# RG-LRU channel loop: forward and backward sums and last-state copies moved from VectorE to GpSimd for the first three trips

A Trainium2 kernel in raw Bass, reviewed for correctness before it was run.

## The reference

~~~python
import jax, jax.numpy as jnp
from jax import lax
import numpy as np
D_MODEL = 1024
BATCH = 1
SEQ = 128
DEPTH = 1
DEC_BATCH = 1
DEC_SEQ = 512
PAST_LEN = 128
GRID_W = 64
D_RNN = D_MODEL
RNN_HEADS = 16
RNN_BLOCK = D_RNN // RNN_HEADS
RG_CONV_W = 4
RG_C = 8.0
D_CONV = D_MODEL
CONV_K = 31
N_EXPERTS = 16
EC_CAPACITY = 2
D_FF_E = 2 * D_MODEL
D_IN = D_RNN + 2 * D_CONV + 2 * D_MODEL
EPS = 1e-6
kernel_name = 'hybrid_rglru_conformer_ecmoe_diffusion_step'
def rmsnorm(x, g):
    xf = x.astype(jnp.float32)
    y = xf * lax.rsqrt(jnp.mean(xf * xf, axis=-1, keepdims=True) + EPS)
    return (y * g.astype(jnp.float32)).astype(x.dtype)
def layernorm(x, g, b):
    xf = x.astype(jnp.float32)
    mu = jnp.mean(xf, axis=-1, keepdims=True)
    var = jnp.mean(jnp.square(xf - mu), axis=-1, keepdims=True)
    y = (xf - mu) * lax.rsqrt(var + EPS)
    return (y * g.astype(jnp.float32) + b.astype(jnp.float32)).astype(x.dtype)
def dwconv_seq(u, w, b, pad_l, pad_r):
    C = u.shape[-1]
    y = lax.conv_general_dilated(u, w[:, None, :].astype(u.dtype), window_strides=(1,),
                                 padding=[(pad_l, pad_r)],
                                 dimension_numbers=('NWC', 'WIO', 'NWC'),
                                 feature_group_count=C)
    return y + b.astype(u.dtype)
def dwconv_grid_vertical(u, w, b):
    B, L, C = u.shape
    rows = L // GRID_W
    ug = u.reshape(B, rows, GRID_W, C)
    y = lax.conv_general_dilated(ug, w[:, None, None, :].astype(u.dtype), window_strides=(1, 1),
                                 padding=[(CONV_K // 2, CONV_K // 2), (0, 0)],
                                 dimension_numbers=('NHWC', 'HWIO', 'NHWC'),
                                 feature_group_count=C)
    return y.reshape(B, L, C) + b.astype(u.dtype)
def _lru_combine(left, right):
    a1, b1 = left
    a2, b2 = right
    return a1 * a2, a2 * b1 + b2
def rglru_direction(xc, gate_w, gate_b, lam, h0, reverse):
    B, L, R = xc.shape
    xh = xc.reshape(B, L, RNN_HEADS, RNN_BLOCK)
    gates = jnp.einsum('blhi,ghij->gblhj', xh, gate_w.astype(jnp.float32)).reshape(2, B, L, R)
    gates = gates + gate_b.astype(jnp.float32)[:, None, None, :]
    r = jax.nn.sigmoid(gates[0])
    i = jax.nn.sigmoid(gates[1])
    log_a = -RG_C * r * jax.nn.softplus(-lam.astype(jnp.float32))
    a = jnp.exp(log_a)
    bterm = jnp.sqrt(-jnp.expm1(2.0 * log_a)) * (i * xc)
    a_cum, h_zero = lax.associative_scan(_lru_combine, (a, bterm), reverse=reverse, axis=1)
    h = a_cum * h0[:, None, :] + h_zero
    h_last = h[:, 0] if reverse else h[:, -1]
    return h, h_last
def rglru_branch(xr, h0_f, h0_b, conv_w, conv_b, gate_w, gate_b, lam):
    pad_l = RG_CONV_W // 2
    xc = dwconv_seq(xr, conv_w, conv_b, pad_l, RG_CONV_W - 1 - pad_l).astype(jnp.float32)
    h_f, last_f = rglru_direction(xc, gate_w[0], gate_b[0], lam[0], h0_f.astype(jnp.float32), False)
    h_b, last_b = rglru_direction(xc, gate_w[1], gate_b[1], lam[1], h0_b.astype(jnp.float32), True)
    return (h_f + h_b).astype(xr.dtype), last_f, last_b
def conformer_branch(xv, xg, grid, dw_w, dw_b, ln_g, ln_b):
    u = xv * jax.nn.sigmoid(xg)
    if grid:
        u = dwconv_grid_vertical(u, dw_w, dw_b)
    else:
        u = dwconv_seq(u, dw_w, dw_b, CONV_K // 2, CONV_K // 2)
    return jax.nn.silu(layernorm(u, ln_g, ln_b))
def ec_moe(v, w_router, w_e1, w_e3, w_e2):
    B, n, D = v.shape
    cap = EC_CAPACITY * n // N_EXPERTS
    affin = jax.nn.softmax((v @ w_router).astype(jnp.float32), axis=-1)
    g, idx = lax.top_k(jnp.swapaxes(affin, 1, 2), cap)
    xe = jax.vmap(lambda xb, ib: xb[ib])(v, idx)
    hdn = jax.nn.silu(jnp.einsum('becd,edf->becf', xe, w_e1)) * jnp.einsum('becd,edf->becf', xe, w_e3)
    ye = jnp.einsum('becf,efd->becd', hdn, w_e2) * g[..., None].astype(v.dtype)
    out = jax.vmap(lambda ib, yb: jnp.zeros((n, D), yb.dtype).at[ib.reshape(-1)].add(yb.reshape(-1, D)))(idx, ye)
    return out
def trunk_layer(x, mod, h0_f, h0_b, grid, norm1_g, norm2_g, w_in, rnn_conv_w, rnn_conv_b,
                rnn_gate_w, rnn_gate_b, rnn_lambda, w_rnn_out, conv_dw_w, conv_dw_b,
                conv_ln_g, conv_ln_b, w_conv_out, w_out, w_router, w_e1, w_e3, w_e2):
    sh1, sc1, g1, sh2, sc2, g2 = jnp.split(mod[:, None, :].astype(x.dtype), 6, axis=-1)
    u = rmsnorm(x, norm1_g) * (1 + sc1) + sh1
    z = u @ w_in
    xr, xv, xg, ga, gb = jnp.split(z, [D_RNN, D_RNN + D_CONV, D_RNN + 2 * D_CONV,
                                      D_RNN + 2 * D_CONV + D_MODEL], axis=-1)
    y_a, last_f, last_b = rglru_branch(xr, h0_f, h0_b, rnn_conv_w, rnn_conv_b,
                                       rnn_gate_w, rnn_gate_b, rnn_lambda)
    y_b = conformer_branch(xv, xg, grid, conv_dw_w, conv_dw_b, conv_ln_g, conv_ln_b)
    merged = jax.nn.sigmoid(ga) * (y_a @ w_rnn_out) + jax.nn.sigmoid(gb) * (y_b @ w_conv_out)
    x = x + g1 * (merged @ w_out)
    v = rmsnorm(x, norm2_g) * (1 + sc2) + sh2
    x = x + g2 * ec_moe(v, w_router, w_e1, w_e3, w_e2)
    return x, last_f, last_b
def setup_inputs(seed: int = 0) -> dict:
    key = jax.random.key(seed)
    ks = jax.random.split(key, 32)
    f32 = jnp.float32
    nrm = lambda k, shape, s: jax.random.normal(k, shape, f32) * s
    u = jax.random.uniform(ks[12], (DEPTH, 2, D_RNN), f32, minval=0.9, maxval=0.999)
    a0 = u ** (1.0 / RG_C)
    lam = jnp.log(a0) - jnp.log1p(-a0)
    return {
        'x_prompt': nrm(ks[0], (BATCH, SEQ, D_MODEL), 1.0),
        'x_sample': nrm(ks[1], (DEC_BATCH, DEC_SEQ, D_MODEL), 1.0),
        'state_rglru': nrm(ks[2], (DEC_BATCH, DEPTH, 2, D_RNN), 0.5),
        'c': nrm(ks[3], (DEC_BATCH, D_MODEL), 1.0),
        'c_ctx': nrm(ks[4], (D_MODEL,), 1.0),
        'norm1_g': 1.0 + nrm(ks[5], (DEPTH, D_MODEL), 0.02),
        'norm2_g': 1.0 + nrm(ks[6], (DEPTH, D_MODEL), 0.02),
        'w_mod': nrm(ks[7], (DEPTH, D_MODEL, 6 * D_MODEL), 0.5 * D_MODEL ** -0.5),
        'b_mod': nrm(ks[8], (DEPTH, 6 * D_MODEL), 0.01),
        'w_in': nrm(ks[9], (DEPTH, D_MODEL, D_IN), D_MODEL ** -0.5),
        'rnn_conv_w': nrm(ks[10], (DEPTH, RG_CONV_W, D_RNN), RG_CONV_W ** -0.5),
        'rnn_conv_b': nrm(ks[11], (DEPTH, D_RNN), 0.01),
        'rnn_gate_w': nrm(ks[13], (DEPTH, 2, 2, RNN_HEADS, RNN_BLOCK, RNN_BLOCK), RNN_BLOCK ** -0.5),
        'rnn_gate_b': nrm(ks[14], (DEPTH, 2, 2, D_RNN), 0.01),
        'rnn_lambda': lam,
        'w_rnn_out': nrm(ks[15], (DEPTH, D_RNN, D_MODEL), D_RNN ** -0.5),
        'conv_dw_w': nrm(ks[16], (DEPTH, CONV_K, D_CONV), CONV_K ** -0.5),
        'conv_dw_b': nrm(ks[17], (DEPTH, D_CONV), 0.01),
        'conv_ln_g': 1.0 + nrm(ks[18], (DEPTH, D_CONV), 0.02),
        'conv_ln_b': nrm(ks[19], (DEPTH, D_CONV), 0.01),
        'w_conv_out': nrm(ks[20], (DEPTH, D_CONV, D_MODEL), D_CONV ** -0.5),
        'w_out': nrm(ks[21], (DEPTH, D_MODEL, D_MODEL), D_MODEL ** -0.5),
        'w_router': nrm(ks[22], (DEPTH, D_MODEL, N_EXPERTS), D_MODEL ** -0.5),
        'w_e1': nrm(ks[23], (DEPTH, N_EXPERTS, D_MODEL, D_FF_E), D_MODEL ** -0.5),
        'w_e3': nrm(ks[24], (DEPTH, N_EXPERTS, D_MODEL, D_FF_E), D_MODEL ** -0.5),
        'w_e2': nrm(ks[25], (DEPTH, N_EXPERTS, D_FF_E, D_MODEL), D_FF_E ** -0.5),
        'final_norm_g': 1.0 + nrm(ks[26], (D_MODEL,), 0.02),
    }
def reference(x_prompt, x_sample, state_rglru, c, c_ctx, norm1_g, norm2_g, w_mod, b_mod, w_in,
              rnn_conv_w, rnn_conv_b, rnn_gate_w, rnn_gate_b, rnn_lambda, w_rnn_out,
              conv_dw_w, conv_dw_b, conv_ln_g, conv_ln_b, w_conv_out, w_out, w_router,
              w_e1, w_e3, w_e2, final_norm_g):
    x = x_prompt
    bp = x.shape[0]
    zeros_h = jnp.zeros((bp, D_RNN), jnp.float32)
    ctx_states = []
    for l in range(DEPTH):
        lp = (norm1_g[l], norm2_g[l], w_in[l], rnn_conv_w[l], rnn_conv_b[l], rnn_gate_w[l],
              rnn_gate_b[l], rnn_lambda[l], w_rnn_out[l], conv_dw_w[l], conv_dw_b[l],
              conv_ln_g[l], conv_ln_b[l], w_conv_out[l], w_out[l], w_router[l],
              w_e1[l], w_e3[l], w_e2[l])
        mod_ctx = jax.nn.silu(c_ctx)[None, :] @ w_mod[l] + b_mod[l]
        x, last_f, last_b = trunk_layer(x, mod_ctx, zeros_h, zeros_h, False, *lp)
        ctx_states.append(jnp.stack([last_f, last_b], axis=1).astype(x_prompt.dtype))
    y_prompt = rmsnorm(x, final_norm_g)
    new_state_rglru = jnp.stack(ctx_states, axis=1)
    x = x_sample
    for l in range(DEPTH):
        lp = (norm1_g[l], norm2_g[l], w_in[l], rnn_conv_w[l], rnn_conv_b[l], rnn_gate_w[l],
              rnn_gate_b[l], rnn_lambda[l], w_rnn_out[l], conv_dw_w[l], conv_dw_b[l],
              conv_ln_g[l], conv_ln_b[l], w_conv_out[l], w_out[l], w_router[l],
              w_e1[l], w_e3[l], w_e2[l])
        mod = jax.nn.silu(c) @ w_mod[l] + b_mod[l]
        x, _, _ = trunk_layer(x, mod, state_rglru[:, l, 0], state_rglru[:, l, 1], True, *lp)
    y_sample = rmsnorm(x, final_norm_g)
    return (y_prompt, y_sample, new_state_rglru)
_drawn_inputs = setup_inputs
def setup_inputs(seed=0):
    import zlib
    import numpy as np
    out = dict(_drawn_inputs(seed))
    spreads = {}
    factors = {'norm1_g': 5.482,
     'norm2_g': 8.0,
     'rnn_gate_b': 8.0,
     'conv_dw_b': 8.0,
     'conv_ln_g': 8.0,
     'conv_ln_b': 8.0,
     'final_norm_g': 2.781}
    for name, (base, spread) in spreads.items():
        noise = np.random.default_rng([zlib.crc32(name.encode()), seed]).standard_normal(out[name].shape)
        drawn = base * np.exp(spread * noise) if base else spread * noise
        out[name] = __import__('jax').numpy.asarray(drawn.astype(out[name].dtype))
    for name, factor in factors.items():
        out[name] = (out[name] * factor).astype(out[name].dtype)
    return out
~~~

## The kernel before

This version passed the check below.

Parts that the change does not touch are left out, as marked.

~~~python
from contextlib import ExitStack
import concourse.bass as bass
from concourse import mybir
P = 128
D = 1024
KD = D // P
NP, NS = 128, 512
N = NP + NS
NT = N // P
HALF = N // 2
GRID_W = 64
GRID_H = NS // GRID_W
TAPS4 = 4
TAPS31 = 31
MID = TAPS31 // 2
E = 16
FF = 2 * D
KF = FF // P
CAP_P = 2 * NP // E
CAP_S = 2 * NS // E
CAP = CAP_S + CAP_P
DIN = 5 * D
EPS = 1e-6
RG_C = 8.0
R_LATE, R_PROMPT = 32, 64
S0 = NP + 3
LX = 644
LXP = LX + TAPS4
ALU = mybir.AluOpType
ACT = mybir.ActivationFunctionType
AX = mybir.AxisListType
# ... lines 32 to 35 left out
G_STATE, G_RCB, G_CDB, G_RCW, G_GB, G_LAM, G_CDW, G_NLAM = 0, 2, 3, 4, 8, 12, 14, 45
NG = 47
NCOLS = C_TAB + 8 * NG
SLOT = 4096
NSLOT = 6
WA_OFF = 0
TEMPS = 2 * SLOT
GATE_BANKS = (4, 0, 6, 2)
MOE_SLOTS = [0, 1, 2, 3, 4, 5]
MOD_BUFS = 7
MOD_BANKS = (4, 5, 4)
# ... lines 47 to 73 left out
def trunk_layer(nc, a):
# ... lines 75 to 87 left out
    mod_rows = nc.dram_tensor("mod_rows", [2, 6 * D], F32, kind="Internal").ap()
    xn_dram = nc.dram_tensor("xn_dram", [N, D], F32, kind="Internal").ap()
    acc_dram = nc.dram_tensor("acc_dram", [N, D], F32, kind="Internal").ap()
    with ExitStack() as ctx:
        place = {}
        def sb(name, shape, dt=F32):
            place[name] = -(-nc.sbuf_base // 32) * 32
            return ctx.enter_context(nc.sbuf_tensor(name, shape, dt))
        def rounded(name, under, at, *shape):
            return nc.alloc_sbuf_tensor_at(name, [P, *shape], F32R, offset=place[under] + 4 * at)
        def sem(name):
            return ctx.enter_context(nc.semaphore(name))
# ... lines 100 to 138 left out
        ps = ctx.enter_context(nc.psum_tensor("ps", [P, 8, 512], F32))
# ... lines 140 to 236 left out
        ut_prompt = sem("ut_prompt")
        wa_loaded = [sem(f"wa_loaded{k}") for k in range(3)]
        gw_loaded = sem("gw_loaded")
        xr_done = sem("xr_done")
        xv_done = sem("xv_done")
        xg_done = sem("xg_done")
        gate_done = sem("gate_done")
        xr_copied = sem("xr_copied")
        cur_ready = sem("cur_ready")
        taps_ready = sem("taps_ready")
        tap0_ready = sem("tap0_ready")
        xc_ready = sem("xc_ready")
        xg_sig = sem("xg_sig")
        glu_ready = sem("glu_ready")
        gate_sig = sem("gate_sig")
        decay_sq = sem("decay_sq")
        in_sq = sem("in_sq")
        in_root = sem("in_root")
        ix_ready = sem("ix_ready")
        conv_done = sem("conv_done")
        cv_copied = sem("cv_copied")
        lru_done = sem("lru_done")
        last_turned = sem("last_turned")
        last_ready = sem("last_ready")
        state_stored = sem("state_stored")
        ln_summed = sem("ln_summed")
        ln_centred = sem("ln_centred")
        ln_squared = sem("ln_squared")
        ln_folded = sem("ln_folded")
        ln_sq_summed = sem("ln_sq_summed")
        ln_var = sem("ln_var")
        ln_root = sem("ln_root")
        ln_scaled = sem("ln_scaled")
        a_hi_ready = sem("a_hi_ready")
        a_split = sem("a_split")
        x_reloaded = sem("x_reloaded")
        piece_loaded = [sem(f"piece_loaded{n}") for n in range(4)]
        piece_hi = sem("piece_hi")
        piece_split = sem("piece_split")
        piece_used = sem("piece_used")
        tile_done = sem("tile_done")
        gate_ready = sem("gate_ready")
        m_ready = sem("m_ready")
# ... lines 280 to 348 left out
        GROUPS = [(w_in, 3 * D), (w_in, 3 * D + 512), (w_ro, 0), (w_ro, 512),
                  (w_in, 4 * D), (w_co, 0), (w_in, 4 * D + 512), (w_co, 512), (w_out, 0), (w_out, 512)]
        GATES, MERGES = (0, 1, 4, 6), (2, 3, 5, 7)
        BANKS = [0, 1, 2, 3, 4, 7]
# ... lines 353 to 373 left out
        def _(eng):
# ... lines 375 to 379 left out
            def load_a(i, kind):
                eng.dma_start(wa(kind), w_in[:, :, bass.ds(i * 256 + kind * D, 256)]).then_inc(wa_loaded[kind], 16)
            def load_gates(i):
                for t in range(2):
# ... lines 384 to 387 left out
            for t in range(NT):
                eng.dma_start(xr[:, t, :], x_prompt if t == 0 else x_sample[t - 1]).then_inc(x_loaded, 16)
            for n in range(2 * KD):
                load_mod(n)
# ... lines 392 to 407 left out
            for q in range(36):
                if q < 4:
                    eng.wait_ge(xg_done if q >= 2 else xv_done, 8)
                else:
                    piece_done(eng, q - 4)
# ... lines 413 to 419 left out
                for t in {32: (0,), 33: (1,), 34: (2,), 35: (3, 4)}.get(q, ()):
                    eng.dma_start(xr[:, t, :], x_prompt if t == 0 else x_sample[t - 1]).then_inc(x_reloaded, 16)
                if q == 12:
                    eng.wait_ge(last_ready, 1)
# ... lines 424 to 445 left out
            with eng.Fori(0, E - 1) as i:
                for n in range(12):
# ... lines 448 to 452 left out
                    else:
                        src = w_e2_rows[:, bass.ds(e * 4 + (m - 8), 1), :, :].rearrange("p q k f -> p (q k) f")
                    product_done(eng, i, n)
                    eng.dma_start(chunk(m), src).then_inc(w_loaded[MOE_SLOTS[m % NSLOT]], 16)
# ... lines 457 to 462 left out
            for t in range(NT):
                eng.wait_ge(out_ready, t + 1)
                eng.dma_start(a["y_prompt"][0] if t == 0 else a["y_sample"][0].rearrange("(t p) d -> t p d", p=P)[t - 1],
                              xr[:, t, :]).then_inc(out_stored, 16)
            eng.wait_ge(out_stored, 16 * NT)
            eng.wait_ge(state_stored, 16)
        @block.gpsimd
        def _(eng):
# ... lines 471 to 482 left out
            def rows_of(v):
                return v.rearrange("(r p) -> r p", p=P)
            vec_in(C_BMOD, 0, rows_of(a["b_mod"][0]))
            vec_in(C_N1, 0, rows_of(a["norm1_g"][0]))
            vec_in(C_N2, 0, rows_of(a["norm2_g"][0]))
            vec_in(C_LNG, 0, rows_of(a["conv_ln_g"][0]))
            vec_in(C_LNB, 0, rows_of(a["conv_ln_b"][0]))
            vec_in(C_TAB, 0, a["state_rglru"][0, 0].rearrange("s (r p) -> (s r) p", p=P))
            vec_in(C_TAB + 8 * G_RCB, 0, rows_of(a["rnn_conv_b"][0]))
            vec_in(C_TAB + 8 * G_CDB, 0, rows_of(a["conv_dw_b"][0]))
            vec_in(0, 1, a["rnn_conv_w"][0].rearrange("s (r p) -> (s r) p", p=P))
            vec_in(32, 1, a["rnn_gate_b"][0].rearrange("s g (r p) -> (s g r) p", p=P))
            vec_in(64, 1, a["rnn_lambda"][0].rearrange("s (r p) -> (s r) p", p=P))
            taps = a["conv_dw_w"][0].rearrange("s (r p) -> (s r) p", p=P)
            vec_in(0, 2, taps[0:P])
            vec_in(0, 3, taps[P:8 * TAPS31])
            for i in range(3):
                eng.wait_ge(mod_row_ready, i + 1)
                for s in range(2):
                    eng.dma_start(mod_rows[s, i * (2 * D):(i + 1) * (2 * D)].rearrange("(j c) -> j c", j=4), mod_sums[i][s:P:32, :])\
                        .then_inc(mod_row_stored, 16)
            with eng.Fori(0, 4) as i:
                for n in range(4):
                    t, d = n // 2, n % 2
                    eng.wait_ge(gate_sig, i * 8 + (2 * n + 2))
                    eng.wait_ge(xc_ready, i * 2 + (t + 1))
                    eng.tensor_tensor(lr_i[:, t, d, :], lr_i[:, t, d, :], xc[:, t, :], ALU.mult).then_inc(ix_ready, 1)
                for t in range(2):
                    eng.wait_ge(conv_done, i * 2 + (t + 1))
                    eng.tensor_copy(cu[:, bass.ds(i * 2 + t, 1), :], cv[:, t:t + 1, :]).then_inc(cv_copied, 1)
            eng.wait_ge(gate_done, 4 * 8)
            eng.memset(packed, 0.0).then_inc(groups_cleared, 1)
            eng.wait_ge(groups_cleared, 1)
            eng.memset(idx_off[0:R_LATE, :], float(NP)).then_inc(groups_cleared, 1)
            eng.wait_ge(groups_cleared, 2)
            eng.memset(idx_off[R_LATE:R_PROMPT, :], float(NP + NS // 2)).then_inc(groups_cleared, 1)
            eng.wait_ge(groups_cleared, 3)
            eng.memset(idx_off[R_PROMPT:96, :], 0.0).then_inc(groups_cleared, 1)
            eng.wait_ge(groups_cleared, 4)
            eng.memset(soft_groups[:, :, 0:2, :], 0.0).then_inc(groups_cleared, 1)
            eng.wait_ge(groups_cleared, 5)
            eng.memset(soft_groups[:, :, 2, :], -1.0).then_inc(groups_cleared, 1)
            def gather(col):
                step.did(eng.tensor_copy(idx_g[:, :], idx_t[:, bass.ds(col, 1)]))
                step.wait()
                eng.indirect_dma_start(out=xe, out_offset=None, in_=xn_dram,
                                       in_offset=bass.IndirectOffsetOnAxis(ap=idx_g[:, 0:1], axis=0))\
                    .then_inc(xe_loaded, 16)
            eng.wait_ge(idx_ready, 3)
            eng.wait_ge(rows_stored, 16 * 2 * NT)
            eng.indirect_dma_start(out=xe, out_offset=None, in_=xn_dram,
                                   in_offset=bass.IndirectOffsetOnAxis(ap=idx_t[:, 0:1], axis=0)).then_inc(xe_loaded, 16)
            step.restart()
            with eng.Fori(0, E) as i:
                eng.wait_ge(xe_turned, i + 2)
                eng.wait_ge(xe_loaded, i * 16 + 16)
                gather(i + 1)
                step.did(eng.tensor_copy(idx_s[:, :], idx_t[:, bass.ds(i, 1)]))
                step.wait()
                eng.wait_ge(ye_ready, i + 1)
                eng.indirect_dma_start(out=acc_dram, out_offset=bass.IndirectOffsetOnAxis(ap=idx_s[:, 0:1], axis=0),
                                       in_=ye, in_offset=None, compute_op=ALU.add).then_inc(scattered, 16)
                step.restart()
                eng.wait_ge(scattered, i * 16 + 16)
        @block.scalar
        def _(eng):
# ... lines 549 to 586 left out
            eng.wait_ge(consts_ready, 4)
            def a_high(i, kind, first=False):
                eng.wait_ge(wa_loaded[kind], i * 16 + 16)
                if kind == 2:
# ... lines 591 to 594 left out
            def copy_xr(i):
                for t in range(2):
                    eng.wait_ge(xr_done, i * 2 + (t + 1))
                    b = 2 * t
                    eng.activation(xpad[:, t, 2:2 + NP], ps[:, b, 0:NP], ACT.Copy)
                    eng.activation(xpad[:, t, S0 + 2:S0 + 2 + HALF - NP], ps[:, b, NP:HALF], ACT.Copy)
                    eng.activation(xpad[:, t, S0 + 2 + HALF - NP:S0 + 2 + NS], ps[:, b + 1, 0:HALF], ACT.Copy)\
                        .then_inc(xr_copied, 1)
            def piece_high(q):
                eng.wait_ge(piece_loaded[q % 4], 16 * (q // 4 + 1))
                if q < 4:
                    eng.wait_ge(xr_done if q < 2 else xg_done, 8)
                else:
                    piece_done(eng, q - 4)
                eng.activation(b_hi[q % 4][:, :, :], b_raw[:, q % 4, :, :], ACT.Copy).then_inc(piece_hi, 1)
            def gates_of(g):
                n = GATES.index(g)
                for t in range(NT):
                    eng.wait_ge(tile_done, NT * g + t + 1)
                    if n >= 2:
                        eng.wait_ge(m_ready, NT * (0, 2)[n - 2] + t + 1)
                    eng.activation((gate_rows2 if g == 1 else gate_rows)[t], ps[:, tile_bank(NT * g + t), :], ACT.Sigmoid)\
                        .then_inc(gate_ready, 1)
            def first_tap(i):
                eng.wait_ge(taps_ready, i + 1)
                eng.wait_ge(xr_copied, i * 2 + 2)
                for t in range(2):
                    eng.activation(xc[:, t, :], xpad[:, t, 0:LX], ACT.Identity, scale=cur_taps[:, G_RCW - G_RCB, t:t + 1],
                                   bias=cur_taps[:, 0, t:t + 1]).then_inc(tap0_ready, 1)
            def act_channels(i, final):
                eng.wait_ge(cur_ready, i + 1)
                for t in range(2):
                    eng.wait_ge(xg_done, i * 2 + (t + 1))
                    eng.activation(sg[:, t, :].rearrange("p (h c) -> p h c", h=2), ps[:, 2 * t:2 * t + 2, 0:HALF], ACT.Sigmoid)\
                        .then_inc(xg_sig, 1)
                if final:
                    piece_high(0)
                    piece_high(1)
                else:
                    a_high(i + 1, 0)
                    a_high(i + 1, 1)
                for n in range(8):
                    t, d, g = n // 4, n // 2 % 2, n % 2
                    b = GATE_BANKS[n % 4]
                    dst = (lr_r, lr_i)[g][:, t, d, :].rearrange("p (h c) -> p h c", h=2)
                    eng.wait_ge(gate_done, i * 8 + (n + 1))
                    eng.activation(dst, ps[:, b:b + 2, 0:LX // 2], ACT.Sigmoid,
                                   bias=cur[:, G_GB + 2 * d + g, t:t + 1]).then_inc(gate_sig, 1)
                eng.wait_ge(gate_sig, i * 8 + 8)
                for n in range(4):
                    t, d = n // 2, n % 2
                    step.did(eng.activation(lr_a[:, t, d, :], lr_r[:, t, d, :], ACT.Exp, scale=cur[:, G_NLAM + d, t:t + 1]))
                    step.did(eng.activation(lr_r[:, t, d, :], lr_r[:, t, d, :], ACT.Tanh, scale=cur[:, G_LAM + d, t:t + 1]))
                    step.wait(1)
                    eng.activation(lr_q[:, t, d, :], lr_a[:, t, d, :], ACT.Square).then_inc(decay_sq, 1)
                if final:
                    for q in range(2, 6):
                        piece_high(q)
                    gates_of(0)
                else:
                    a_high(i + 1, 2)
                    eng.wait_ge(xc_ready, i * 2 + 2)
                    copy_xr(i + 1)
                for n in range(4):
                    t, d = n // 2, n % 2
                    eng.wait_ge(in_sq, i * 4 + (n + 1))
                    eng.activation(lr_q[:, t, d, :], lr_q[:, t, d, :], ACT.Sqrt).then_inc(in_root, 1)
                if not final:
                    eng.wait_ge(ix_ready, i * 4 + 4)
                    first_tap(i + 1)
                step.restart()
            a_high(0, 0, first=True)
            a_high(0, 1, first=True)
            copy_mod(2)
            a_high(0, 2, first=True)
            copy_xr(0)
            first_tap(0)
            with eng.Fori(0, 3) as i:
                act_channels(i, False)
            act_channels(3, True)
            def squares(k0, k1):
                for k in range(k0, k1):
                    eng.wait_ge(ln_centred, k + 1)
                    eng.activation(ln_fold[:, N * k:N * k + N], cu[:, k, :], ACT.Square).then_inc(ln_squared, 1)
            def yb_high(k0, k1):
                for k in range(k0, k1):
                    eng.wait_ge(ln_scaled, k + 1)
                    for out in (y_hi, cu):
                        ins = eng.activation(out[:, k, :], cu[:, k, :], ACT.Silu, scale=cols[:, C_LNG + k:C_LNG + k + 1],
                                             bias=cols[:, C_LNB + k:C_LNB + k + 1])
                    ins.then_inc(yb_hi_ready, 1)
            piece_high(6)
            piece_high(7)
            eng.wait_ge(lru_done, 4)
            for h in range(2):
                eng.activation(y_hi[:, 4 * h:4 * h + 4, :], ya[:, 4 * h:4 * h + 4, :], ACT.Copy).then_inc(y_hi_ready, 1)
            piece_high(8)
            piece_high(9)
            gates_of(1)
            piece_high(10)
            squares(0, 2)
            piece_high(11)
            squares(2, 4)
            piece_high(12)
            squares(4, 6)
            piece_high(13)
            squares(6, 8)
            eng.wait_ge(ln_var, 1)
            eng.activation(ln_rs, ln_rs, ACT.Sqrt).then_inc(ln_root, 1)
            piece_high(14)
            piece_high(15)
            for g in range(3, 7):
                if g == 4:
                    eng.wait_ge(tile_done, NT * 4)
                    yb_high(0, 4)
# ... lines 710 to 778 left out
            def hi_h(i, half):
                eng.wait_ge(h_turned, i * 2 + (half + 1))
                eng.activation(h_hi[:, 8 * half:8 * half + 8, :].rearrange("p (b k) c -> p b (k c)", b=2),
                               ps[:, 6:8, 0:4 * CAP], ACT.Copy).then_inc(h_hi_ready, 1)
            def act_expert(i, final):
                for m in range(2, 12):
                    hi_piece(i, m, (i, m - 2))
# ... lines 786 to 817 left out
        def _(eng):
            step = Steps(eng, dve_step)
            def inverse_root(ssq_sem, n, ms_sem, root_sem, t0, t1):
                eng.wait_ge(ssq_sem, n)
                eng.tensor_scalar(rstat[:, 1, t0:t1], rstat[:, 0, t0:t1], 1.0 / D, EPS, ALU.mult, ALU.add).then_inc(ms_sem, 1)
            def mod_columns(i):
                eng.wait_ge(mod_turned, i + 1)
# ... lines 825 to 830 left out
            def modulated(dst, v, c):
                eng.wait_ge(modc_ready, 1 if v == 1 else 3)
                for s in range(2):
                    ins = eng.scalar_tensor_tensor(out=dst[:, :, s], in0=modc[:, v * KD:v * KD + KD, s], scalar=1.0,
                                                   in1=cols[:, c:c + KD], op0=ALU.add, op1=ALU.mult)
                ins.then_inc(a12_ready, 1)
                eng.wait_ge(a12_ready, 1 if v == 1 else 2)
            inverse_root(ssq_ready, NT, ms_ready, root_ready, 0, NT)
            eng.wait_ge(cols_turned, 1)
# ... lines 840 to 892 left out
            def piece_low(q):
                eng.wait_ge(piece_hi, q + 1)
                eng.tensor_tensor(b_lo[:, q % 4, :, :], b_raw[:, q % 4, :, :], b_hi[q % 4][:, :, :].bitcast(F32), ALU.subtract)\
                    .then_inc(piece_split, 1)
            def next_low(i, final, kind, pieces):
                if final:
                    for q in pieces:
# ... lines 900 to 902 left out
            def copy_taps(i):
                eng.tensor_copy(cur_taps[:, :, :], table[:, G_RCB:G_RCW + 1, bass.ds(i * 2, 2)]).then_inc(taps_ready, 1)
            def dve_channels(i, final):
                eng.tensor_copy(cur[:, :, :], table[:, :, bass.ds(i * 2, 2)]).then_inc(cur_ready, 1)
                eng.wait_ge(cur_ready, i + 1)
                for k in range(1, TAPS4):
                    for t in range(2):
                        if k == 1:
                            eng.wait_ge(tap0_ready, i * 2 + (t + 1))
                        else:
                            step.wait(0 if k == TAPS4 - 1 and t == 1 else 1)
                        ins = eng.scalar_tensor_tensor(out=xc[:, t, :], in0=xpad[:, t, k:k + LX], scalar=cur[:, G_RCW + k, t:t + 1],
                                                       in1=xc[:, t, :], op0=ALU.mult, op1=ALU.add)
                        if k < TAPS4 - 1:
                            step.did(ins)
                        else:
                            ins.then_inc(xc_ready, 1)
                for t in range(2):
# ... lines 921 to 925 left out
                eng.wait_ge(glu_ready, i * 2 + 2)
                next_low(i, final, 0, (0, 1))
                behind = {}
                for t in range(2):
                    step.did(eng.tensor_scalar(cv[:, t, :], glu[:, t, :], cur[:, G_CDW + MID, t:t + 1], cur[:, G_CDB, t:t + 1],
                                               ALU.mult, ALU.add))
                    behind[t, True] = behind[t, False] = step.n
                for n, (k, lo, hi, s) in enumerate(ranges):
                    if n == len(ranges) // 2:
                        next_low(i, final, 1, (2, 3))
                    for t in range(2):
                        eng.wait_ge(dve_step, behind[t, lo < NP])
                        ins = eng.scalar_tensor_tensor(out=cv[:, t, lo:hi], in0=glu[:, t, lo + s:hi + s],
                                                       scalar=cur[:, G_CDW + k, t:t + 1], in1=cv[:, t, lo:hi],
                                                       op0=ALU.mult, op1=ALU.add)
                        if n < len(ranges) - 1:
                            step.did(ins)
                            behind[t, lo < NP] = step.n
                        else:
                            ins.then_inc(conv_done, 1)
                next_low(i, final, 2, (4, 5))
                for n in range(4):
                    t, d = n // 2, n % 2
                    eng.wait_ge(decay_sq, i * 4 + (n + 1))
                    eng.scalar_tensor_tensor(out=lr_q[:, t, d, :], in0=lr_q[:, t, d, :], scalar=1.0, in1=lr_r[:, t, d, :],
                                             op0=ALU.add, op1=ALU.mult).then_inc(in_sq, 1)
                for n in range(4):
                    t, d = n // 2, n % 2
                    eng.wait_ge(in_root, i * 4 + (n + 1))
                    eng.wait_ge(ix_ready, i * 4 + (n + 1))
                    step.did(eng.tensor_tensor(lr_q[:, t, d, :], lr_q[:, t, d, :], lr_i[:, t, d, :], ALU.mult))
                if not final:
                    copy_taps(i + 1)
                step.wait()
                for n in range(4):
                    t, d = n // 2, n % 2
                    for lo, hi, h0 in ((0, NP, 0.0), (S0, S0 + NS, cur[:, G_STATE + d, t:t + 1])):
                        h, av, bv = lr_r[:, t, d, lo:hi], lr_a[:, t, d, lo:hi], lr_q[:, t, d, lo:hi]
                        if d:
                            h, av, bv = h[:, ::-1], av[:, ::-1], bv[:, ::-1]
                        step.did(eng.tensor_tensor_scan(out=h, data0=av, data1=bv, initial=h0, op0=ALU.mult, op1=ALU.add))
                    if n == 1:
                        next_low(i, final, None, (6,))
                step.wait()
                for t in range(2):
                    for lo, to, n in ((0, 0, NP), (S0, NP, NS)):
                        step.did(eng.tensor_tensor(ya[:, bass.ds(i * 2 + t, 1), to:to + n].rearrange("p a c -> p (a c)"),
                                                   lr_r[:, t, 0, lo:lo + n], lr_r[:, t, 1, lo:lo + n], ALU.add))
                step.did(eng.tensor_copy(last[:, 0, bass.ds(i * 2, 2)], lr_r[:, :, 0, NP - 1]))
                eng.wait_ge(cv_copied, i * 2 + 2)
                eng.tensor_copy(last[:, 1, bass.ds(i * 2, 2)], lr_r[:, :, 1, 0]).then_inc(lru_done, 1)
                step.restart()
            copy_taps(0)
            a_low(0, 2)
            with eng.Fori(0, 3) as i:
                dve_channels(i, False)
            dve_channels(3, True)
            def centre(k0, k1):
                for k in range(k0, k1):
                    eng.tensor_tensor(cu[:, k, :], cu[:, k, :], ln_mu, ALU.add).then_inc(ln_centred, 1)
            def yb_low(k0, k1):
                for k in range(k0, k1):
                    eng.wait_ge(yb_hi_ready, k + 1)
                    eng.tensor_tensor(yb_lo[:, k, :], cu[:, k, :], y_hi[:, k, :].bitcast(F32), ALU.subtract).then_inc(yb_split, 1)
            def merge_tiles(g):
                order = MERGES.index(g)
                rows = gate_rows2 if g == 3 else gate_rows
                for t in range(NT):
                    n = NT * g + t
                    eng.wait_ge(tile_done, n + 1)
                    eng.wait_ge(gate_ready, NT * order + t + 1)
                    m = merged[:, t, 512 * (order % 2):512 * (order % 2) + 512]
                    if g < 4:
                        eng.tensor_tensor(m, rows[t], ps[:, tile_bank(n), :], ALU.mult).then_inc(m_ready, 1)
                    else:
                        step.did(eng.tensor_tensor(rows[t], rows[t], ps[:, tile_bank(n), :], ALU.mult))
                        step.wait()
                        eng.tensor_tensor(m, m, rows[t], ALU.add).then_inc(m_ready, 1)
            piece_low(7)
            for h in range(2):
                eng.wait_ge(y_hi_ready, h + 1)
                eng.tensor_tensor(ya_lo[:, 4 * h:4 * h + 4, :], ya[:, 4 * h:4 * h + 4, :], y_hi[:, 4 * h:4 * h + 4, :].bitcast(F32),
                                  ALU.subtract).then_inc(y_split, 1)
            piece_low(8)
# ... lines 1010 to 1012 left out
            def fold_channels(rows):
                half = KD * N // 2
                step.did(eng.tensor_tensor(ln_fold[:, 0:half], rows[:, 0:half], rows[:, half:2 * half], ALU.add))
                step.wait()
                step.did(eng.tensor_tensor(ln_fold[:, 0:half // 2], ln_fold[:, 0:half // 2], ln_fold[:, half // 2:half], ALU.add))
                step.wait()
                eng.tensor_tensor(ln_fold[:, 0:N], ln_fold[:, 0:N], ln_fold[:, N:2 * N], ALU.add).then_inc(ln_folded, 1)
            fold_channels(cu_f)
            piece_low(10)
# ... lines 1022 to 1058 left out
            for k in range(4):
# ... lines 1060 to 1063 left out
                if k == 0:
                    eng.wait_ge(slot_rows_loaded, 16 * 3)
                    eng.tensor_tensor(g2b, g2b, bias2, ALU.add).then_inc(rows_ready, 1)
                    for table, column in ((xe_scale, a2), (xe_shift, modc[:, 24:24 + KD, :])):
                        for s, lo, hi in ((1, 0, CAP_S), (0, CAP_S, CAP)):
# ... lines 1069 to 1084 left out
            def residual(h, t):
# ... lines 1086 to 1090 left out
                step.wait()
                eng.tensor_tensor(x, x, prod[:, n % 2, :], ALU.add).then_inc(x2_ready, 1)
            def copy_late(t):
                eng.wait_ge(late_turned, t + 1)
# ... lines 1095 to 1101 left out
            def logits(t):
                eng.wait_ge(logit_done, t + 1)
                eng.wait_ge(r2_ready, t + 1)
                eng.scalar_tensor_tensor(out=soft[:, t, :], in0=ps[:, (4, 7)[t % 2], 0:E], scalar=rstat[:, 3, t:t + 1],
                                         in1=logit_shift[:, min(t, 1), :], op0=ALU.mult, op1=ALU.add).then_inc(logit_read, 1)
            for s in range(2):
                eng.tensor_copy(pick_row[:, s, :], ident[0:2, s:s + 1].broadcast_to([2, P])).then_inc(shift_rows_ready, 1)
# ... lines 1109 to 1178 left out
            for first, last_row, out, n in ((0, E, packed[0:E, 0, 0:CAP_S], CAP_S),
                                            (R_LATE, R_LATE + E, packed[R_LATE:R_LATE + E, 0, 0:CAP_S][:, ::-1], CAP_S),
                                            (R_PROMPT, R_PROMPT + E, packed[R_PROMPT:R_PROMPT + E, 0, CAP_S:CAP], CAP_P)):
                eng.tensor_scalar(out, idx[first:last_row, 0:n], idx_off[first:last_row, :], None, ALU.add).then_inc(top_ready, 1)
            eng.wait_ge(top_turned, 1)
            i_early, i_late = (ps[0:CAP_S, 0, c:c + E] for c in (0, R_LATE))
# ... lines 1185 to 1193 left out
            step.wait()
            eng.tensor_tensor(idx_t[0:CAP_S, 0:E], idx_f[:, :], pick[:, 1, :], ALU.add).then_inc(idx_ready, 1)
            eng.wait_ge(idx_ready, 1)
            step.did(eng.tensor_tensor(gate_t[0:CAP_S, :], v_early, gate_t[0:CAP_S, :], ALU.max))
# ... lines 1198 to 1202 left out
            def modulate_xe(n):
# ... lines 1204 to 1207 left out
                step.wait()
                eng.tensor_tensor(xeT[:, :, :], xeT[:, :, :], xe_shift, ALU.add).then_inc(xe_modulated, 1)
            def split_piece(i, m):
                for half in range(2):
# ... lines 1212 to 1224 left out
            def split_h(i, half):
                eng.wait_ge(h_hi_ready, i * 2 + (half + 1))
                hi, lo = (x[:, 8 * half:8 * half + 8, :].rearrange("p (b k) c -> p b (k c)", b=2) for x in (h_hi, h_lo))
                eng.tensor_tensor(lo, ps[:, 6:8, 0:4 * CAP], hi.bitcast(F32), ALU.subtract).then_inc(hT_ready, 1)
            def output(i):
                product_done(eng, i, 11)
                gate = gate_t[:, E - 1:E] if type(i) is int else gate_t[:, bass.ds(i, 1)]
                eng.scalar_tensor_tensor(out=ye.rearrange("c (b f) -> c b f", b=2), in0=ps[0:CAP, 4:6, :], scalar=gate,
                                         in1=g2b.rearrange("c (b f) -> c b f", b=2), op0=ALU.mult, op1=ALU.mult)\
                    .then_inc(ye_ready, 1)
            def dve_expert(i, final):
                for m in range(2, 12):
                    split_piece(i, m)
# ... lines 1238 to 1259 left out
            for h in range(2):
                step.wait(1 - h)
                eng.tensor_tensor(halves[h], halves[h], xe_shift[:, 4 * h:4 * h + 4, :], ALU.add).then_inc(xe_modulated, 1)
            for h in range(2):
                eng.wait_ge(xe_hi_ready, h + 1)
# ... lines 1265 to 1283 left out
        def _(eng):
# ... lines 1285 to 1338 left out
            with eng.Fori(0, 4) as i:
                for n in range(6):
# ... lines 1341 to 1347 left out
                    for k in range(KD):
                        for h in range(2):
                            for part, (w, x) in enumerate(((hi, u_hi), (lo, u_hi), (hi, u_lo))):
                                ins = eng.matmul(ps[:, b + h, 0:HALF], w[:, k, :], x[:, k, HALF * h:HALF * h + HALF],
                                                 start=k == 0 and part == 0, stop=k == KD - 1 and part == 2)
                    ins.then_inc((xr_done, xv_done, xg_done)[kind], 1)
                eng.wait_ge(gw_loaded, i * 64 + 64)
                for n in range(8):
                    t, d, g = n // 4, n // 2 % 2, n % 2
                    b = GATE_BANKS[n % 4]
                    if g == 0 and d == 0:
                        eng.wait_ge(xc_ready, i * 2 + (t + 1))
                    if n == 0 or n == 2:
                        eng.wait_ge(glu_ready, i * 2 + (n // 2 + 1))
                    if n >= 4:
                        eng.wait_ge(gate_sig, i * 8 + (n - 3))
                    for h in range(2):
                        ins = eng.matmul(ps[:, b + h, 0:LX // 2], gw[:, t, 2 * d + g, :],
                                         xc[:, t, LX // 2 * h:LX // 2 * (h + 1)], start=True, stop=True)
                    ins.then_inc(gate_done, 1)
                eng.wait_ge(gate_sig, i * 8 + 8)
            def bank_free(g, t):
                n = NT * g + t - 6
                if n >= 0:
                    readers, last_one = (GATES, gate_ready) if n // NT in GATES else (MERGES, m_ready)
                    eng.wait_ge(last_one, NT * readers.index(n // NT) + n % NT + 1)
            def products(g, p, x_hi, x_lo):
# ... lines 1375 to 1378 left out
                        bank_free(g, t)
                    for kk in range(2):
                        k = 2 * p + kk
                        for n, (x, w) in enumerate(((x_hi, b_hi[q % 4][:, kk, :]), (x_hi, b_lo[:, q % 4, kk, :]),
                                                    (x_lo, b_hi[q % 4][:, kk, :]))):
                            ins = eng.matmul(ps[:, tile_bank(NT * g + t), :], x[:, k, P * t:P * t + P], w,
                                             start=k == 0 and n == 0, stop=k == KD - 1 and n == 2)
                    if p == 3:
                        ins.then_inc(tile_done, 1)
                if p < 3:
                    ins.then_inc(piece_used, 1)
            def turn_merged(k):
                eng.wait_ge(m_ready, NT * (3 if k < 4 else 4))
                if k:
                    eng.wait_ge(mt_split, k)
                for t in range(NT):
                    ins = eng.transpose(turned_merged[:, P * t:P * t + P], merged[:, t, P * k:P * k + P], ident[:, :])
                ins.then_inc(mt_turned, 1)
            for g in range(2):
                for p in range(4):
                    products(g, p, u_hi, u_lo)
            eng.wait_ge(lru_done, 4)
            eng.wait_ge(gate_ready, NT + 1)
            eng.transpose(ps[0:16, 7, 0:P], flat(last), ident[:, :]).then_inc(last_turned, 1)
            def ones_times_fold(n, done):
                eng.wait_ge(ln_folded, n)
                for h in range(2):
                    ins = eng.matmul(ps[:, 5 + h, 0:HALF], ones[:, :], ln_fold[:, HALF * h:HALF * h + HALF], start=True, stop=True)
                ins.then_inc(done, 1)
            eng.wait_ge(last_ready, 1)
            for g in range(2, 8):
                for p in range(4):
                    if g in GATES:
                        products(g, p, u_hi, u_lo)
                    elif g < 4:
                        if g == 2:
                            eng.wait_ge(y_split, p // 2 + 1)
                        products(g, p, y_hi, ya_lo)
                    else:
                        if g == 5:
                            eng.wait_ge(yb_split, 2 * p + 2)
                        products(g, p, y_hi, yb_lo)
                    if g == 7:
# ... lines 1422 to 1571 left out
_INS = ["x_prompt", "x_sample", "state_rglru", "c", "c_ctx", "norm1_g", "norm2_g", "w_mod", "b_mod", "w_in",
        "rnn_conv_w", "rnn_conv_b", "rnn_gate_w", "rnn_gate_b", "rnn_lambda", "w_rnn_out", "conv_dw_w", "conv_dw_b",
        "conv_ln_g", "conv_ln_b", "w_conv_out", "w_out", "w_router", "w_e1", "w_e3", "w_e2", "final_norm_g"]
_OUTS = [("y_prompt", (1, NP, D)), ("y_sample", (1, NS, D)), ("new_state", (1, 1, 2, D))]
def kernel(**inputs):
# ... lines 1577 to 1581 left out
    for name in _INS:
        x = np.ascontiguousarray(inputs[name])
        arrays[f"in_{name}"] = x
        args[name] = nc.dram_tensor(f"in_{name}", x.shape, mybir.dt.from_np(x.dtype), kind="ExternalInput").ap()
    for name, shape in _OUTS:
        args[name] = nc.dram_tensor(f"out_{name}", shape, F32, kind="ExternalOutput").ap()
# ... lines 1588 to 1591 left out
~~~

## The change

The end of each RG-LRU trip added the forward and backward scans into `ya` and copied the two final states into `last`, all on VectorE. The change gives this work to GpSimd for trips 0 to 2, so VectorE can start the next trip's taps at once. The last trip stays on VectorE, where no next trip follows to overlap with. `scan_done` tells GpSimd that a channel tile's scans have ended. `sum_done`, primed with 2 by a memset of `last`, tells ScalarE that `lr_r` may be overwritten and lets the later readers know that the first six tiles are complete.

~~~diff
--- before.py
+++ after.py
@@ -254,8 +254,10 @@
         in_root = sem("in_root")
         ix_ready = sem("ix_ready")
         conv_done = sem("conv_done")
         cv_copied = sem("cv_copied")
+        scan_done = sem("scan_done")
+        sum_done = sem("sum_done")
         lru_done = sem("lru_done")
         last_turned = sem("last_turned")
         last_ready = sem("last_ready")
         state_stored = sem("state_stored")
@@ -500,17 +502,31 @@
                 eng.wait_ge(mod_row_ready, i + 1)
                 for s in range(2):
                     eng.dma_start(mod_rows[s, i * (2 * D):(i + 1) * (2 * D)].rearrange("(j c) -> j c", j=4), mod_sums[i][s:P:32, :])\
                         .then_inc(mod_row_stored, 16)
-            with eng.Fori(0, 4) as i:
+            def pool_channels(i, final):
                 for n in range(4):
                     t, d = n // 2, n % 2
                     eng.wait_ge(gate_sig, i * 8 + (2 * n + 2))
                     eng.wait_ge(xc_ready, i * 2 + (t + 1))
                     eng.tensor_tensor(lr_i[:, t, d, :], lr_i[:, t, d, :], xc[:, t, :], ALU.mult).then_inc(ix_ready, 1)
                 for t in range(2):
                     eng.wait_ge(conv_done, i * 2 + (t + 1))
                     eng.tensor_copy(cu[:, bass.ds(i * 2 + t, 1), :], cv[:, t:t + 1, :]).then_inc(cv_copied, 1)
+                if final:
+                    return
+                for t in range(2):
+                    eng.wait_ge(scan_done, i * 2 + (t + 1))
+                    for lo, to, n in ((0, 0, NP), (S0, NP, NS)):
+                        ins = eng.tensor_tensor(ya[:, bass.ds(i * 2 + t, 1), to:to + n].rearrange("p a c -> p (a c)"),
+                                                lr_r[:, t, 0, lo:lo + n], lr_r[:, t, 1, lo:lo + n], ALU.add)
+                    for d, c in ((0, NP - 1), (1, 0)):
+                        ins = eng.tensor_copy(last[:, d, bass.ds(i * 2 + t, 1)], lr_r[:, t, d, c:c + 1])
+                    ins.then_inc(sum_done, 1)
+            eng.memset(last[:, :, :], 0.0).then_inc(sum_done, 2)
+            with eng.Fori(0, 3) as i:
+                pool_channels(i, False)
+            pool_channels(3, True)
             eng.wait_ge(gate_done, 4 * 8)
             eng.memset(packed, 0.0).then_inc(groups_cleared, 1)
             eng.wait_ge(groups_cleared, 1)
             eng.memset(idx_off[0:R_LATE, :], float(NP)).then_inc(groups_cleared, 1)
@@ -637,8 +653,10 @@
                     t, d, g = n // 4, n // 2 % 2, n % 2
                     b = GATE_BANKS[n % 4]
                     dst = (lr_r, lr_i)[g][:, t, d, :].rearrange("p (h c) -> p h c", h=2)
                     eng.wait_ge(gate_done, i * 8 + (n + 1))
+                    if n % 4 == 0:
+                        eng.wait_ge(sum_done, i * 2 + (n // 4 + 1))
                     eng.activation(dst, ps[:, b:b + 2, 0:LX // 2], ACT.Sigmoid,
                                    bias=cur[:, G_GB + 2 * d + g, t:t + 1]).then_inc(gate_sig, 1)
                 eng.wait_ge(gate_sig, i * 8 + 8)
                 for n in range(4):
@@ -684,9 +702,10 @@
                                              bias=cols[:, C_LNB + k:C_LNB + k + 1])
                     ins.then_inc(yb_hi_ready, 1)
             piece_high(6)
             piece_high(7)
-            eng.wait_ge(lru_done, 4)
+            eng.wait_ge(sum_done, 8)
+            eng.wait_ge(lru_done, 1)
             for h in range(2):
                 eng.activation(y_hi[:, 4 * h:4 * h + 4, :], ya[:, 4 * h:4 * h + 4, :], ACT.Copy).then_inc(y_hi_ready, 1)
             piece_high(8)
             piece_high(9)
@@ -962,19 +981,24 @@
                     for lo, hi, h0 in ((0, NP, 0.0), (S0, S0 + NS, cur[:, G_STATE + d, t:t + 1])):
                         h, av, bv = lr_r[:, t, d, lo:hi], lr_a[:, t, d, lo:hi], lr_q[:, t, d, lo:hi]
                         if d:
                             h, av, bv = h[:, ::-1], av[:, ::-1], bv[:, ::-1]
-                        step.did(eng.tensor_tensor_scan(out=h, data0=av, data1=bv, initial=h0, op0=ALU.mult, op1=ALU.add))
+                        ins = eng.tensor_tensor_scan(out=h, data0=av, data1=bv, initial=h0, op0=ALU.mult, op1=ALU.add)
+                        if final or d == 0 or lo == 0:
+                            step.did(ins)
+                        else:
+                            ins.then_inc(scan_done, 1)
                     if n == 1:
                         next_low(i, final, None, (6,))
                 step.wait()
-                for t in range(2):
-                    for lo, to, n in ((0, 0, NP), (S0, NP, NS)):
-                        step.did(eng.tensor_tensor(ya[:, bass.ds(i * 2 + t, 1), to:to + n].rearrange("p a c -> p (a c)"),
-                                                   lr_r[:, t, 0, lo:lo + n], lr_r[:, t, 1, lo:lo + n], ALU.add))
-                step.did(eng.tensor_copy(last[:, 0, bass.ds(i * 2, 2)], lr_r[:, :, 0, NP - 1]))
                 eng.wait_ge(cv_copied, i * 2 + 2)
-                eng.tensor_copy(last[:, 1, bass.ds(i * 2, 2)], lr_r[:, :, 1, 0]).then_inc(lru_done, 1)
+                if final:
+                    for t in range(2):
+                        for lo, to, n in ((0, 0, NP), (S0, NP, NS)):
+                            step.did(eng.tensor_tensor(ya[:, bass.ds(i * 2 + t, 1), to:to + n].rearrange("p a c -> p (a c)"),
+                                                       lr_r[:, t, 0, lo:lo + n], lr_r[:, t, 1, lo:lo + n], ALU.add))
+                    step.did(eng.tensor_copy(last[:, 0, bass.ds(i * 2, 2)], lr_r[:, :, 0, NP - 1]))
+                    eng.tensor_copy(last[:, 1, bass.ds(i * 2, 2)], lr_r[:, :, 1, 0]).then_inc(lru_done, 1)
                 step.restart()
             copy_taps(0)
             a_low(0, 2)
             with eng.Fori(0, 3) as i:
@@ -1396,9 +1420,10 @@
                 ins.then_inc(mt_turned, 1)
             for g in range(2):
                 for p in range(4):
                     products(g, p, u_hi, u_lo)
-            eng.wait_ge(lru_done, 4)
+            eng.wait_ge(sum_done, 8)
+            eng.wait_ge(lru_done, 1)
             eng.wait_ge(gate_ready, NT + 1)
             eng.transpose(ps[0:16, 7, 0:P], flat(last), ident[:, :]).then_inc(last_turned, 1)
             def ones_times_fold(n, done):
                 eng.wait_ge(ln_folded, n)
~~~

## The check

The check is the build for the chip, then a run in the instruction-level simulator with its race detector on. The run must end, and the outputs must be finite and agree with the reference within bounds. The ways it can end:

A. it passes
B. a data race: two accesses to the same memory (SBUF, PSUM or DRAM) that nothing orders, a PSUM bank conflict among them
C. a semaphore race: a wait that different increments can meet, or an increment or clear that is not ordered with a wait and can change what the wait sees
D. deadlock or hang: instructions wait on each other for ever, whether the build finds the cycle, the simulator stops, or the run times out
E. NaN or inf turns up in an output or on the way
F. wrong values: finite, but they differ from the reference by more than the check allows
G. a read of memory that was never written or still holds another tile's data, or an access out of bounds
H. the build refuses the kernel: no space, an operand or instruction that the hardware rules do not allow, or a check of the builder such as low-precision accumulation
I. the chip stops the program with an error

## The review, before the run

**`lr_r`: VectorE scans, then GpSimd reads.** Per `t` the scans run d=0 prompt, d=0 sample, d=1 prompt, d=1 sample. Only the last of them takes `ins.then_inc(scan_done, 1)`, so in-order completion covers all four. That gives 2 per trip and 6 over three trips. GpSimd waits for `i * 2 + (t + 1)`, which runs from 1 to 6. The counts match.

**`lr_r`: GpSimd reads, then ScalarE overwrites.** ScalarE waits for `sum_done >= i * 2 + (n // 4 + 1)` at n=0 and n=4.
- The memset gives 2, so trip 0 needs 1 and 2 and passes.
- Trip 1 needs 3 and 4, which are the two sums of trip 0.
- Trip 3 needs 7 and 8, and the total is 2 + 6 = 8.
- n=1..3 touch only t=0 and n=5..7 only t=1, so one wait per four gates is enough.
- The increment sits on the second `last` copy, after both `ya` adds on the same queue.
- `lr_a`, `lr_q` and the next scans come after `gate_sig` reaches 8, so they inherit this order.

**`last`.** The memset and the later copies have no direct wait between them. They are ordered through `sum_done`, ScalarE's sigmoids, `decay_sq`, VectorE's scans and `scan_done`. VectorE's final writes to columns 6 and 7 follow the same chain. The columns 127 (d=0) and 0 (d=1) match the old code.

**`ya`.** GpSimd fills tiles 0 to 5 and VectorE fills 6 and 7. ScalarE's `y_hi` copy and the transpose on TensorE both wait for `sum_done` 8 and `lru_done` 1. `lru_done` is now incremented once, in the final trip only, and both shown waits were changed from 4. An unshown wait with the old count would hang, but none is visible. The `ya` subtraction on VectorE follows `y_hi_ready`, so it is ordered through ScalarE.

**`cur`, the place that deserves the least trust.** In trips 0 to 2 the last scan, t=1 d=1 sample, is no longer counted by `step.did`, so `step.wait()` does not cover it. It reads `cur[:, G_STATE + d, t:t + 1]` as its initial value. The next trip's `eng.tensor_copy(cur[:, :, :], ...)` overwrites that word. This is a write after a read on one in-order engine, with no semaphore between. The version that passed has the same pattern on ScalarE: `yb_high` reads `cu[:, k, :]` into `y_hi` and then writes `cu[:, k, :]` with no wait. The detector therefore seems to accept it. No read after write is left open: in the final trip all eight scans go through `step.did`, and `step.wait()` precedes the adds.

**`sg`.** It is written early in the next trip, after `cur_ready` but before any `sum_done` wait. Its placement is hidden. If it shared bytes with `lr_r`, GpSimd's late reads would race. Sharing with `lr_a`, `lr_q` or `cv` remains safe, because `cur_ready` follows the scans and the kept `cv_copied` wait. `glu`, `xc` and the weight halves are live together with `lr_r`, so they cannot share it.

**Deadlock.** GpSimd does the `lr_i` products, then the `cv` copies, then the sums. VectorE needs the first for its scans and the second at the end of the trip, and it never waits for the sums. ScalarE needs the sums only in the next trip. There is no cycle.

**Step counter.** It restarts each trip as before, and no other engine is shown waiting for it.

**Build.** `.then_inc(sum_done, 2)` is an increment other than 1 on a compute instruction. The Trainium skill's overview page describes compute semaphores as stepping by 1, so a refusal is possible but not likely. Two more semaphores are allocated. The dynamic slices on `ya` and `last` repeat forms already used, and no GpSimd operand is in PSUM.

**Numerics.** The same fp32 adds run on another engine, with the same ranges `(0, 0, NP)` and `(S0, NP, NS)`. All bytes read were written by the scans.

A 0.78, B 0.09, C 0.02, D 0.03, E 0.005, F 0.015, G 0.01, H 0.045, I 0.005

Forecast: A

## The result

The version failed with a data race.

~~~text
RaceCondition: Single-core race (core 0)
WRITE(cur) without proper synchronization with prior op READ(cur) which is DVE instruction #170, but this WRITE is only synchronized with DVE instructions through #169.
Prior Instruction I-1816 : DVE TensorScalarPtr out=[dt.float32@ring_set+10766:[[24576, 128], [-1, 512]]] in=[dt.float32@ring_set+15918:[[24576, 128], [-1, 512]], dt.float32@cur_set+3:[[94, 128], [1, 1]], dt.float32@ring_set+18494:[[24576, 128], [-1, 512]]] op0=AluOpType.mult reverse0=False op1=AluOpType.add reverse1=False apply_transpose=False is_tensor_scalar_addr=False is_scalar_tensor_tensor=True is_tensor_tensor_scan=True negate_second_output=False  update:S[scan_done]++1
Current Instruction I-1542 : DVE TensorCopy out=[dt.float32@cur_set:[[94, 128], [1, 94]]] in=[dt.float32@cols_set:R[DVE_tmp_1549][[456, 128], [8, 47], [1, 2]]]  update:S[cur_ready]++1
~~~

## The repair

A later version passed the same check. Against the failing version:

~~~diff
--- before.py
+++ after.py
@@ -992,18 +992,20 @@
                 step.wait()
                 eng.wait_ge(cv_copied, i * 2 + 2)
                 if final:
                     for t in range(2):
                         for lo, to, n in ((0, 0, NP), (S0, NP, NS)):
                             step.did(eng.tensor_tensor(ya[:, bass.ds(i * 2 + t, 1), to:to + n].rearrange("p a c -> p (a c)"),
                                                        lr_r[:, t, 0, lo:lo + n], lr_r[:, t, 1, lo:lo + n], ALU.add))
                     step.did(eng.tensor_copy(last[:, 0, bass.ds(i * 2, 2)], lr_r[:, :, 0, NP - 1]))
                     eng.tensor_copy(last[:, 1, bass.ds(i * 2, 2)], lr_r[:, :, 1, 0]).then_inc(lru_done, 1)
+                else:
+                    eng.wait_ge(scan_done, i * 2 + 2)
                 step.restart()
             copy_taps(0)
             a_low(0, 2)
             with eng.Fori(0, 3) as i:
                 dve_channels(i, False)
             dve_channels(3, True)
             def centre(k0, k1):
                 for k in range(k0, k1):
                     eng.tensor_tensor(cu[:, k, :], cu[:, k, :], ln_mu, ALU.add).then_inc(ln_centred, 1)
~~~

## Why

**The fault.** In trips 0 to 2 the change stopped counting some scans with the step semaphore:

`if final or d == 0 or lo == 0:` / `step.did(ins)` / `else:` / `ins.then_inc(scan_done, 1)`

The `else` branch takes the sample part of the backward scan, once for t=0 and once for t=1. The t=1 scan is the last of the eight in a trip. The line `step.wait()` that follows can only wait for scans given to `step.did`. The last of those is the t=1 backward prompt scan, directly before the uncounted one.

The sample scan takes its initial value from `cur[:, G_STATE + d, t:t + 1]`. After it, a non-final trip on VectorE has `step.wait()`, `eng.wait_ge(cv_copied, i * 2 + 2)` and `step.restart()`. The `cv_copied` semaphore is raised by GpSimd's copies of `cv` and says nothing about the scans. The next trip then opens with `eng.tensor_copy(cur[:, :, :], ...)`, which overwrites the word. VectorE never waits on `scan_done`; only GpSimd does.

**How the message fits.** `cur` has 47 × 2 = 94 words per partition. With `G_STATE` = 0, offset 3 is row 1, column 1, so d=1 and t=1. The step of -1 and the count of 512 are the reversed sample range. The update `S[scan_done]++1` names the `else` branch. This is instruction #170. The copy is "only synchronized with DVE instructions through #169", which is the t=1 backward prompt scan, the last one that `step.wait()` covers. The writer addresses its source through a register, so it is the copy inside the loop, in trip 1 or 2. The number #170 is that of the last scan of trip 0, counting VectorE's instructions from the start, so it is the copy that opens trip 1.

**Why the version before passed.** There all eight scans went through `step.did`, and the `step.wait()` after them covered every reader of `cur` among them. What followed in the trip was the `ya` adds and the `last` copies, none of which reads `cur`. The change made a reader of `cur` the last, unwaited instruction of the trip.

**The repair.** It adds two lines in the non-final case:

`else:` / `eng.wait_ge(scan_done, i * 2 + 2)`

Each of trips 0 to 2 raises `scan_done` twice, so `2i + 2` is reached exactly when the last scan of trip i has completed. VectorE therefore cannot start the next copy of `cur` before then. In trip 2 the wait is for 6, which also protects the copy that opens `dve_channels(3, True)`. This is a real ordering by the completion semaphore, not a way around the check. VectorE waits here for its own scan and not for GpSimd's sums of that trip, so those sums do not hold up the next copy of `cur`.

The repair changes nothing else, so the rest of the change had no part in the failure. That covers the GpSimd sums, the `sum_done` priming with `.then_inc(sum_done, 2)`, ScalarE's new waits and the new `lru_done` count. All of it passed in the later version as it stood.

**Not settled.** The earlier, passing version has write-after-read pairs without a wait on ScalarE, such as `for out in (y_hi, cu):` in `yb_high`. The runs do not show why the detector accepts those and refuses this pair on VectorE. The engine, the in-place elementwise shape and the scalar operand all differ. The alternative of counting the t=1 scan with `step.did`, with some other signal to GpSimd, is not run.

## On a chip

Not settled. The Trainium skill's VectorE page reports stale data for a same-engine read after write without a semaphore, but gives no measurement for this write after read, and its tensor-engine page calls the VectorE queue strict FIFO. If the copy did overtake the scan's read of its initial value, the t=1 backward sample scan would start from the next trip's state; nothing shown says that it does.

## The review in hindsight

The review named the cause and chose another letter. Under `cur` it identified the exact scan, the missing cover of `step.wait()` and the copy that overwrites the word, and called it the place that deserves the least trust. It then gave B only 0.09.

The step that went wrong is: "The detector therefore seems to accept it." It rested on one precedent, `yb_high`, which runs on ScalarE. There the second instruction reads and writes the same `cu[:, k, :]` in place, with the same shape as the first. The failing pair is on VectorE, and its read is a one-word scalar operand of a scan. That the acceptance carries over was assumed without checking.

The version before offered a closer comparison. On this engine and for this buffer, its `step.wait()` after eight `step.did` scans stood between every scan and the next copy of `cur`. The instructions shown after that wait in a trip touched only `ya`, `last` and `lr_r`. The change removed an order that the passing code had, and no line replaced it. No VectorE pair of the same kind in the lines shown supported the claim that this was safe.

The counts for `scan_done`, `sum_done` and `lru_done`, and the judgement on `.then_inc(sum_done, 2)`, agree with the later run.

## What to carry to other kernels

When an instruction's increment moves from one semaphore to another, list every wait that counted on the old one, including waits on the same engine, and find what now orders each buffer the instruction reads or writes. Check the last instruction of a loop body against the first instruction of the next trip. Here the detector refused a VectorE overwrite of a word that an earlier, unwaited VectorE instruction reads. Do not take an accepted pair on one engine as proof for a differently shaped pair on another.
